# Scratch target of the Sqrt table warm-up on the scalar engine ahead of the second feed-forward block

A Trainium2 kernel in raw Bass, reviewed for correctness before it was run.

## The reference

~~~python
import jax, jax.numpy as jnp
from jax import lax
import numpy as np
D_MODEL = 1024
BATCH = 1
SEQ = 512
DEPTH = 1
DEC_BATCH = 8
DEC_SEQ = 4
PAST_LEN = 4096
PAGE_SIZE = 128
S5_WIDTH = D_MODEL // 2
S5_GROUP = 16
S5_GROUPS = S5_WIDTH // S5_GROUP
S5_STATE = 64
MLA_HEADS = 8
QK_NOPE = 64
QK_ROPE = 32
V_DIM = 64
Q_LORA = 384
KV_LORA = 256
ROPE_BASE = 10000.0
Q_BLOCK = 128
D_FF = 2816
NORM_EPS = 1e-6
IN_WIDTH = S5_WIDTH + Q_LORA + KV_LORA + QK_ROPE + 2 * D_MODEL
SPLITS = (S5_WIDTH, S5_WIDTH + Q_LORA, S5_WIDTH + Q_LORA + KV_LORA,
          S5_WIDTH + Q_LORA + KV_LORA + QK_ROPE, S5_WIDTH + Q_LORA + KV_LORA + QK_ROPE + D_MODEL)
kernel_name = "hybrid_s5_mla_macaron_step"
def _rms(x, g):
    xf = x.astype(jnp.float32)
    inv = lax.rsqrt(jnp.mean(xf * xf, axis=-1, keepdims=True) + NORM_EPS)
    return (xf * inv * g.astype(jnp.float32)).astype(x.dtype)
def _swiglu(x, w_gate, w_up, w_down):
    return (jax.nn.silu(x @ w_gate) * (x @ w_up)) @ w_down
def _rope_angles(pos):
    inv_freq = 1.0 / (ROPE_BASE ** (jnp.arange(0, QK_ROPE, 2, dtype=jnp.float32) / QK_ROPE))
    ang = pos.astype(jnp.float32)[:, None] * inv_freq[None, :]
    return jnp.cos(ang), jnp.sin(ang)
def _apply_rope(x, cos, sin):
    xf = x.astype(jnp.float32)
    x1, x2 = xf[..., :QK_ROPE // 2], xf[..., QK_ROPE // 2:]
    return jnp.concatenate([x1 * cos - x2 * sin, x1 * sin + x2 * cos], axis=-1).astype(x.dtype)
def _cplx_combine(e1, e2):
    a1r, a1i, b1r, b1i = e1
    a2r, a2i, b2r, b2i = e2
    return (a2r * a1r - a2i * a1i,
            a2r * a1i + a2i * a1r,
            a2r * b1r - a2i * b1i + b2r,
            a2r * b1i + a2i * b1r + b2i)
def _s5(u, h0_re, h0_im, a_re, a_im, log_dt, b_re, b_im, c_re, c_im, d_skip):
    f32 = jnp.float32
    bsz, L, _ = u.shape
    uf = u.astype(f32).reshape(bsz, L, S5_GROUPS, S5_GROUP)
    lam_re, lam_im = a_re.astype(f32), a_im.astype(f32)
    dt = jnp.exp(log_dt.astype(f32))[:, None]
    mag = jnp.exp(lam_re * dt)
    ab_re, ab_im = mag * jnp.cos(lam_im * dt), mag * jnp.sin(lam_im * dt)
    den = lam_re * lam_re + lam_im * lam_im
    num_re, num_im = ab_re - 1.0, ab_im
    k_re = (num_re * lam_re + num_im * lam_im) / den
    k_im = (num_im * lam_re - num_re * lam_im) / den
    bu_re = jnp.einsum('blgh,gph->blgp', uf, b_re.astype(f32))
    bu_im = jnp.einsum('blgh,gph->blgp', uf, b_im.astype(f32))
    x_re = k_re * bu_re - k_im * bu_im
    x_im = k_re * bu_im + k_im * bu_re
    h0r, h0i = h0_re.astype(f32), h0_im.astype(f32)
    x_re = x_re.at[:, 0].add(ab_re * h0r - ab_im * h0i)
    x_im = x_im.at[:, 0].add(ab_re * h0i + ab_im * h0r)
    a_seq_re = jnp.broadcast_to(ab_re, x_re.shape)
    a_seq_im = jnp.broadcast_to(ab_im, x_re.shape)
    _, _, h_re, h_im = lax.associative_scan(_cplx_combine, (a_seq_re, a_seq_im, x_re, x_im), axis=1)
    y = (jnp.einsum('blgp,ghp->blgh', h_re, c_re.astype(f32))
         - jnp.einsum('blgp,ghp->blgh', h_im, c_im.astype(f32))
         + d_skip.astype(f32) * uf)
    return y.reshape(bsz, L, S5_WIDTH).astype(u.dtype), h_re[:, -1], h_im[:, -1]
def _mla_attend_prompt(q_lat, q_rope, ckv, krope):
    bsz, L, H, C = q_lat.shape
    n_blk = L // Q_BLOCK
    scale = (QK_NOPE + QK_ROPE) ** -0.5
    k_pos = jnp.arange(L)
    def block(args):
        i, ql, qr = args
        s = (jnp.einsum('bqhc,bkc->bhqk', ql, ckv)
             + jnp.einsum('bqhr,bkr->bhqk', qr, krope)).astype(jnp.float32) * scale
        q_pos = i * Q_BLOCK + jnp.arange(Q_BLOCK)
        s = jnp.where(k_pos[None, :] <= q_pos[:, None], s, -jnp.inf)
        p = jax.nn.softmax(s, axis=-1).astype(ckv.dtype)
        return jnp.einsum('bhqk,bkc->bqhc', p, ckv)
    ql = jnp.moveaxis(q_lat.reshape(bsz, n_blk, Q_BLOCK, H, C), 1, 0)
    qr = jnp.moveaxis(q_rope.reshape(bsz, n_blk, Q_BLOCK, H, QK_ROPE), 1, 0)
    o = lax.map(block, (jnp.arange(n_blk), ql, qr))
    return jnp.moveaxis(o, 0, 1).reshape(bsz, L, H, C)
def _mla_attend_sample(q_lat, q_rope, ckv_new, krope_new, ckv_past, krope_past):
    T = q_lat.shape[1]
    P = ckv_past.shape[1]
    scale = (QK_NOPE + QK_ROPE) ** -0.5
    s_past = (jnp.einsum('bqhc,bkc->bhqk', q_lat, ckv_past)
              + jnp.einsum('bqhr,bkr->bhqk', q_rope, krope_past)).astype(jnp.float32)
    s_new = (jnp.einsum('bqhc,bkc->bhqk', q_lat, ckv_new)
             + jnp.einsum('bqhr,bkr->bhqk', q_rope, krope_new)).astype(jnp.float32)
    s_new = jnp.where(jnp.tril(jnp.ones((T, T), dtype=bool)), s_new, -jnp.inf)
    p = jax.nn.softmax(jnp.concatenate([s_past, s_new], axis=-1) * scale, axis=-1).astype(ckv_new.dtype)
    return (jnp.einsum('bhqk,bkc->bqhc', p[..., :P], ckv_past)
            + jnp.einsum('bhqk,bkc->bqhc', p[..., P:], ckv_new))
def _mixer(u, pos, h0_re, h0_im, ckv_past, krope_past, p):
    bsz, L, _ = u.shape
    proj = u @ p['w_in']
    a_in, c_q, c_kv, k_r, g_a, g_b = jnp.split(proj, SPLITS, axis=-1)
    ys, hT_re, hT_im = _s5(a_in, h0_re, h0_im, p['s5_a_re'], p['s5_a_im'], p['s5_log_dt'],
                           p['s5_b_re'], p['s5_b_im'], p['s5_c_re'], p['s5_c_im'], p['s5_d'])
    z = jax.nn.gelu(ys)
    y_a = (z * jax.nn.sigmoid(z @ p['w_glu'] + p['b_glu'])) @ p['w_a_out']
    cos, sin = _rope_angles(pos)
    ckv = _rms(c_kv, p['g_kv'])
    krope = _apply_rope(k_r, cos, sin)
    q = jnp.einsum('blc,chd->blhd', _rms(c_q, p['g_q']), p['w_uq'])
    q_nope = q[..., :QK_NOPE]
    q_rope = _apply_rope(q[..., QK_NOPE:], cos[:, None, :], sin[:, None, :])
    q_lat = jnp.einsum('blhd,chd->blhc', q_nope, p['w_uk'])
    if ckv_past is None:
        o_lat = _mla_attend_prompt(q_lat, q_rope, ckv, krope)
    else:
        o_lat = _mla_attend_sample(q_lat, q_rope, ckv, krope, ckv_past, krope_past)
    o = jnp.einsum('blhc,chd->blhd', o_lat, p['w_uv']).reshape(bsz, L, MLA_HEADS * V_DIM)
    y_b = o @ p['w_b_out']
    merged = jax.nn.sigmoid(g_a) * y_a + jax.nn.sigmoid(g_b) * y_b
    return merged @ p['w_out'], ckv, krope, hT_re, hT_im
def _layer(h, pos, h0_re, h0_im, ckv_past, krope_past, p):
    h = h + 0.5 * _swiglu(_rms(h, p['g_ffn1']), p['w_ffn1_gate'], p['w_ffn1_up'], p['w_ffn1_down'])
    mix, ckv, krope, hT_re, hT_im = _mixer(_rms(h, p['g_mix']), pos, h0_re, h0_im, ckv_past, krope_past, p)
    h = h + mix
    h = h + 0.5 * _swiglu(_rms(h, p['g_ffn2']), p['w_ffn2_gate'], p['w_ffn2_up'], p['w_ffn2_down'])
    return h, (ckv, krope, hT_re, hT_im)
def _trunk(x, pos, h0_re, h0_im, cache_latent, cache_k_rope, page_table, params, g_final):
    h = x
    outs = []
    for l in range(DEPTH):
        p = jax.tree_util.tree_map(lambda a: a[l], params)
        if page_table is None:
            ckv_past, krope_past = None, None
        else:
            nb, npg = page_table.shape
            ckv_past = cache_latent[l, page_table].reshape(nb, npg * PAGE_SIZE, KV_LORA)
            krope_past = cache_k_rope[l, page_table].reshape(nb, npg * PAGE_SIZE, QK_ROPE)
        h, st = _layer(h, pos, h0_re[l], h0_im[l], ckv_past, krope_past, p)
        outs.append(st)
    ckv = jnp.stack([o[0] for o in outs])
    krope = jnp.stack([o[1] for o in outs])
    s_re = jnp.stack([o[2] for o in outs])
    s_im = jnp.stack([o[3] for o in outs])
    return _rms(h, g_final), ckv, krope, s_re, s_im
def setup_inputs(seed: int = 0) -> dict:
    key = jax.random.key(seed)
    ks = jax.random.split(key, 40)
    f32 = jnp.float32
    n_pages = PAST_LEN // PAGE_SIZE
    n_used = DEC_BATCH * n_pages
    n_pool = (n_used * 5) // 4
    Dp = DEPTH
    def nrm(k, shape, scale):
        return jax.random.normal(k, shape, f32) * scale
    def gain(k, shape):
        return 1.0 + 0.05 * jax.random.normal(k, shape, f32)
    page_table = jax.random.permutation(ks[0], n_pool)[:n_used].reshape(DEC_BATCH, n_pages).astype(jnp.int32)
    n_idx = jnp.arange(S5_STATE, dtype=f32)
    return {
        "x_prompt": nrm(ks[1], (BATCH, SEQ, D_MODEL), 1.0),
        "x_sample": nrm(ks[2], (DEC_BATCH, DEC_SEQ, D_MODEL), 1.0),
        "cache_latent": nrm(ks[3], (Dp, n_pool, PAGE_SIZE, KV_LORA), 1.0),
        "cache_k_rope": nrm(ks[4], (Dp, n_pool, PAGE_SIZE, QK_ROPE), 1.0),
        "state_ssm_re": nrm(ks[5], (Dp, DEC_BATCH, S5_GROUPS, S5_STATE), 0.1),
        "state_ssm_im": nrm(ks[6], (Dp, DEC_BATCH, S5_GROUPS, S5_STATE), 0.1),
        "page_table": page_table,
        "g_ffn1": gain(ks[7], (Dp, D_MODEL)),
        "w_ffn1_gate": nrm(ks[8], (Dp, D_MODEL, D_FF), D_MODEL ** -0.5),
        "w_ffn1_up": nrm(ks[9], (Dp, D_MODEL, D_FF), D_MODEL ** -0.5),
        "w_ffn1_down": nrm(ks[10], (Dp, D_FF, D_MODEL), D_FF ** -0.5),
        "g_mix": gain(ks[11], (Dp, D_MODEL)),
        "w_in": nrm(ks[12], (Dp, D_MODEL, IN_WIDTH), D_MODEL ** -0.5),
        "s5_a_re": -0.5 + 0.01 * jax.random.normal(ks[13], (Dp, S5_GROUPS, S5_STATE), f32),
        "s5_a_im": jnp.pi * n_idx + 0.01 * jax.random.normal(ks[14], (Dp, S5_GROUPS, S5_STATE), f32),
        "s5_log_dt": jax.random.uniform(ks[15], (Dp, S5_GROUPS), f32, minval=float(np.log(0.001)), maxval=float(np.log(0.1))),
        "s5_b_re": nrm(ks[16], (Dp, S5_GROUPS, S5_STATE, S5_GROUP), (2.0 * S5_GROUP) ** -0.5),
        "s5_b_im": nrm(ks[17], (Dp, S5_GROUPS, S5_STATE, S5_GROUP), (2.0 * S5_GROUP) ** -0.5),
        "s5_c_re": nrm(ks[18], (Dp, S5_GROUPS, S5_GROUP, S5_STATE), (2.0 * S5_STATE) ** -0.5),
        "s5_c_im": nrm(ks[19], (Dp, S5_GROUPS, S5_GROUP, S5_STATE), (2.0 * S5_STATE) ** -0.5),
        "s5_d": nrm(ks[20], (Dp, S5_GROUPS, S5_GROUP), 1.0),
        "w_glu": nrm(ks[21], (Dp, S5_WIDTH, S5_WIDTH), S5_WIDTH ** -0.5),
        "b_glu": nrm(ks[22], (Dp, S5_WIDTH), 0.01),
        "w_a_out": nrm(ks[23], (Dp, S5_WIDTH, D_MODEL), S5_WIDTH ** -0.5),
        "g_q": gain(ks[24], (Dp, Q_LORA)),
        "w_uq": nrm(ks[25], (Dp, Q_LORA, MLA_HEADS, QK_NOPE + QK_ROPE), Q_LORA ** -0.5),
        "g_kv": gain(ks[26], (Dp, KV_LORA)),
        "w_uk": nrm(ks[27], (Dp, KV_LORA, MLA_HEADS, QK_NOPE), KV_LORA ** -0.5),
        "w_uv": nrm(ks[28], (Dp, KV_LORA, MLA_HEADS, V_DIM), KV_LORA ** -0.5),
        "w_b_out": nrm(ks[29], (Dp, MLA_HEADS * V_DIM, D_MODEL), (MLA_HEADS * V_DIM) ** -0.5),
        "w_out": nrm(ks[30], (Dp, D_MODEL, D_MODEL), D_MODEL ** -0.5),
        "g_ffn2": gain(ks[31], (Dp, D_MODEL)),
        "w_ffn2_gate": nrm(ks[32], (Dp, D_MODEL, D_FF), D_MODEL ** -0.5),
        "w_ffn2_up": nrm(ks[33], (Dp, D_MODEL, D_FF), D_MODEL ** -0.5),
        "w_ffn2_down": nrm(ks[34], (Dp, D_FF, D_MODEL), D_FF ** -0.5),
        "g_final": gain(ks[35], (D_MODEL,)),
    }
def reference(x_prompt, x_sample, cache_latent, cache_k_rope, state_ssm_re, state_ssm_im, page_table,
              g_ffn1, w_ffn1_gate, w_ffn1_up, w_ffn1_down, g_mix, w_in,
              s5_a_re, s5_a_im, s5_log_dt, s5_b_re, s5_b_im, s5_c_re, s5_c_im, s5_d,
              w_glu, b_glu, w_a_out, g_q, w_uq, g_kv, w_uk, w_uv, w_b_out, w_out,
              g_ffn2, w_ffn2_gate, w_ffn2_up, w_ffn2_down, g_final):
    params = {
        'g_ffn1': g_ffn1, 'w_ffn1_gate': w_ffn1_gate, 'w_ffn1_up': w_ffn1_up, 'w_ffn1_down': w_ffn1_down,
        'g_mix': g_mix, 'w_in': w_in,
        's5_a_re': s5_a_re, 's5_a_im': s5_a_im, 's5_log_dt': s5_log_dt,
        's5_b_re': s5_b_re, 's5_b_im': s5_b_im, 's5_c_re': s5_c_re, 's5_c_im': s5_c_im, 's5_d': s5_d,
        'w_glu': w_glu, 'b_glu': b_glu, 'w_a_out': w_a_out,
        'g_q': g_q, 'w_uq': w_uq, 'g_kv': g_kv, 'w_uk': w_uk, 'w_uv': w_uv, 'w_b_out': w_b_out,
        'w_out': w_out,
        'g_ffn2': g_ffn2, 'w_ffn2_gate': w_ffn2_gate, 'w_ffn2_up': w_ffn2_up, 'w_ffn2_down': w_ffn2_down,
    }
    bsz, L, _ = x_prompt.shape
    zeros_state = jnp.zeros((DEPTH, bsz, S5_GROUPS, S5_STATE), jnp.float32)
    pos_prompt = jnp.arange(L)
    y_prompt, ckv_prompt, krope_prompt, ssm_re_prompt, ssm_im_prompt = _trunk(
        x_prompt, pos_prompt, zeros_state, zeros_state, None, None, None, params, g_final)
    pos_sample = PAST_LEN + jnp.arange(x_sample.shape[1])
    y_sample, ckv_sample, krope_sample, ssm_re_sample, ssm_im_sample = _trunk(
        x_sample, pos_sample, state_ssm_re, state_ssm_im, cache_latent, cache_k_rope, page_table, params, g_final)
    return (y_prompt, y_sample, ckv_prompt, krope_prompt, ckv_sample, krope_sample,
            ssm_re_prompt, ssm_im_prompt, ssm_re_sample, ssm_im_sample)
_drawn_inputs = setup_inputs
def setup_inputs(seed=0):
    import zlib
    import numpy as np
    out = dict(_drawn_inputs(seed))
    spreads = {}
    factors = {'cache_latent': 4.133,
     'cache_k_rope': 7.579,
     's5_a_re': 14.898,
     's5_c_re': 4.683,
     's5_c_im': 4.68,
     'b_glu': 56.16,
     'g_q': 8.0,
     'g_ffn2': 2.891}
    for name, (base, spread) in spreads.items():
        noise = np.random.default_rng([zlib.crc32(name.encode()), seed]).standard_normal(out[name].shape)
        drawn = base * np.exp(spread * noise) if base else spread * noise
        out[name] = __import__('jax').numpy.asarray(drawn.astype(out[name].dtype))
    for name, factor in factors.items():
        out[name] = (out[name] * factor).astype(out[name].dtype)
    return out
~~~

## The kernel before

This version failed with a data race:

~~~text
RaceCondition: Single-core race (core 0)
WRITE(m_rms_83) without proper synchronization with prior op WRITE(m_rms_83) which is Activation instruction #499, but this WRITE is only synchronized with Activation instructions through #496.
Prior Instruction I-4291 : ACT Activation out=[dt.float32@m_rms_83_set:[[544, 128], [1, 1]]] in=[dt.float32@lane_70_set+1:[[2, 128], [1, 1]], 0, 1, 0] func=ActivationFunctionType.Sqrt 
Current Instruction I-4293 : ACT Activation wait:S[ss_done]>=5 out=[dt.float32@m_rms_83_set:[[544, 128], [1, 544]]] in=[dt.float32@e_set:[[2048, 128], [512, 2], [1, 272]], dt.float32@lane_70_set+1:[[2, 128], [1, 1]], 0.0009765625, 0] func=ActivationFunctionType.Sqrt  update:S[rms_done]++1
~~~

Parts that the change does not touch are left out, as marked.

~~~python
import math
import numpy as np
import concourse.bass as bass
from concourse import mybir
FP = mybir.dt.float32
FR = mybir.dt.float32r
U32 = mybir.dt.uint32
I32 = mybir.dt.int32
ALU = mybir.AluOpType
ACT = mybir.ActivationFunctionType
AX = mybir.AxisListType
P = 128
D_MODEL, SEQ, DEC_BATCH, DEC_SEQ = 1024, 512, 8, 4
NEW = DEC_BATCH * DEC_SEQ
TOK = SEQ + NEW
HALF = TOK // 2
KC = D_MODEL // P
D_FF = 2816
BLOCKS = (6, 6, 6, 4)
NB = len(BLOCKS)
HEAD = 2
NLAST = BLOCKS[-1]
S5_WIDTH, S5_GROUP, S5_GROUPS, S5_STATE = 512, 16, 32, 64
UC = S5_WIDTH // P
ST = S5_GROUPS * S5_STATE // P
CH = DEC_SEQ
NCH = SEQ // CH
NC = TOK // CH
SEG = NCH
H, NOPE, ROPE, VD = 8, 64, 32, 64
Q_LORA, KV_LORA = 384, 256
QC, LC = Q_LORA // P, KV_LORA // P
PAGE, N_PAGES = 128, 32
HT = H * DEC_SEQ
GRP = 4
UNIT = 8
UJ = UNIT // GRP
UPB = N_PAGES // UNIT
UNITS = DEC_BATCH * UPB
RING = 20
SCALE = float(np.float32((NOPE + ROPE) ** -0.5))
EPS = 1e-6
MASKED = -1e30
WCH = 8
NRAW = 4
ROUND = 1.5 * 2.0 ** 23
TWO_PI = (6.28125, float(np.float32(2 * math.pi - 6.28125)),
          float(np.float32(2 * math.pi - 6.28125 - float(np.float32(2 * math.pi - 6.28125)))))
PI = 3.1415925
def build(nc, a):
# ... lines 51 to 63 left out
    POOL = a["kv_src"].shape[0]
# ... lines 65 to 83 left out
    G_KV = 4 * KC
    G_Q = G_KV + LC
    DSKIP = G_Q + QC
    BGLU = DSKIP + UC
# ... lines 88 to 95 left out
    gidx32 = new("gidx32", [UNITS * UJ], I32)
    lane = new("lane", [2])
    stat = new("stat", [5, DEC_BATCH * (UPB + 1)])
    astat = new("astat", [3, 4 * H])
    (ARE, AIM, LDT, DT, MAG, TH, NTURN, SINT, SHALF, COST, MAG4, DEN, TA, TB, NR, TC) = range(16)
    RX, RT, RH = 2 * KC * T4, 8 * T4, 2 * max(BLOCKS) * T4
    RS = (2 * ST * SEG + CH * 2 * UC * P + (CH + 1) * 2 * ST * 32 + UC * CH * 32) * 4
    rx, rt, rs, rh = region(RX), region(RT), region(RS), region(RH)
    rw = cursor[0]
    RW = 229344 - rw
# ... lines 106 to 117 left out
    m_sum = inside("m_sum", [TOK], FP, rt, 2 * T4, RT)
    rms = inside("m_rms", [TOK], FP, rt, 3 * T4, RT)
    x7_hi = inside("x7_hi", [7, KC // 2, HALF], FR, rs, 0, RS + RH)
    x7_lo = inside("x7_lo", [7, KC // 2, HALF], FR, rs, 7 * 2 * T4, RS + RH)
    tail = rs + 7 * 4 * T4
    TAIL = 229344 - tail
# ... lines 124 to 135 left out
    NSL = len(sl)
    hv = inside("hv", [8, HALF], FP, rt, 4 * T4, RT)
    x_t1 = inside("x_t1", [KC // 2, HALF], FP, rt, 4 * T4 + 3 * T4 // 2, RT)
    KW = 4
    NWR, NWS = 11, 8
# ... lines 141 to 148 left out
    LAST = (0, P, HALF - P)
# ... lines 150 to 178 left out
    ktrig = at("ktrig", [TOK], FP, h_at + T4)
    rkv = rms
    rq = inside("rq", [TOK], FP, rt, 4 * T4, RT)
    trigq = inside("trigq", [TOK], FP, rt, 5 * T4, RT)
# ... lines 183 to 198 left out
    NKR = len(kr)
    p_n = at("p_n", [2, UJ * PAGE], FP, raw_at + 12288)
    pt_n = at("pt_n", [2, UJ * P], FP, raw_at + 14336)
    NKV = 3
# ... lines 203 to 215 left out
    NG = 3
    gate_m = inside("gate_m", [NG, TOK], FP, rw, 8192, RW)
    NA = NG + 2
# ... lines 219 to 236 left out
    h_kept = nc.dram_tensor("h_kept", [P, KC, TOK], FP, kind="Internal").ap()
    gates = nc.dram_tensor("gates", [2 * KC, P, TOK], FP, kind="Internal").ap()
    e = nc.alloc_psum_tensor("e", [P, 4, 512], FP)
    d = nc.alloc_psum_tensor("d", [P, 2, 2, 512], FP)
    GU = [2 * n for n in BLOCKS]
    MIX = ("u0", "u1", "c0", "c1", "c2", "g0", "u2", "u3", "g1", "r", "v0", "g2", "v1", "g3")
    NGP = 4
    S_MIX = 2 * D_FF // P + NB * KC
    S_Q = S_MIX + len(MIX)
    S_G = S_Q + H // 2
    S_GLU = S_G + 2 * KC - NGP
    S_A = S_GLU + UC // 2
    S_B = S_A + KC // 2
    S_OUT = S_B + KC // 2
    S_FFN2 = S_OUT + KC
    T_Q = S_MIX + len(MIX)
    T_B = T_Q + H
    T_OUT = T_B + KC
    T_FFN2 = T_OUT + KC
    E_LAST = T_FFN2 + 2 * HEAD
# ... lines 257 to 263 left out
    NU = len(UNITS2)
    UNIT_OF = {j: n for n, j in enumerate(UNITS2)}
    ORDER = []
# ... lines 267 to 269 left out
    NP = len(ORDER)
    T_LAST = T_FFN2 + 2 * HEAD + NP
    AT = {x: k for k, x in enumerate(ORDER)}
    KIND = {"P1": 0, "P2": 1, "P3": 2, "P5": 3, "P6": 4, "P7": 5, "P4": 6}
    X_ORDER = (0, 5, 4, 3, 1, 2, 6)
# ... lines 275 to 278 left out
    HELD = {"A11": (0, 5), "X": (1, 6), "A12": (2, 7), "A22": (3, 9, 10), "Y": (4, 8)}
    FROM = {"P1": "A11", "P2": "A12", "P7": "X", "P6": "A11", "P3": "A12", "P4": "A22", "P5": "Y"}
    READ = {"A11": (0, 0), "A12": (0, 1), "A22": (1, 1), "X": (0, 0), "Y": (1, 0)}
    ADDED = {"X": (1, 0), "Y": (1, 1)}
    LAST_READ = {"A11": "P6", "A12": "P3", "X": "P7", "A22": "P4", "Y": "P5"}
    LAST_HELD = (("X", NU), ("A11", NU), ("A22", NU), ("Y", NU), ("X", NU + 1), ("A12", NU), ("A11", NU + 1), ("A22", NU + 1))
# ... lines 285 to 324 left out
    NQ = (sum(BLOCKS) - NLAST) // 2
    SUMS_AT, HI_AT, LO_AT = ({hidden_steps(q)[i]: q for q in range(NQ)} for i in range(3))
    assert len(SUMS_AT) == len(HI_AT) == len(LO_AT) == NQ and len(set(BLOCKS[:-1])) == 1
    L_FREE = AT["P4", UNIT_OF["d", (NB - 2, KC // 2 - 1)]]
    L_THIRD = AT["P5", NU - 1]
    W_IN = {"r": 0, "v0": 1, "v1": 2, "c0": 3, "c1": 4, "c2": 5, "u0": 6, "u1": 7, "u2": 8, "u3": 9}
    J_GLU = 2 * (2 * KC - NGP)
    J_A = J_GLU + 2 * UC
    JOBS = J_A + 2 * KC
    Y_BANK = (2, 2, 2, 0)
# ... lines 335 to 346 left out
    J_POST = J_A + 8
# ... lines 348 to 409 left out
    LAST_FREE = (1, 2, 5, 6, 7, 8, 9, 10)
# ... lines 411 to 427 left out
    sem = {n: nc.alloc_semaphore(n) for n in sem_names}
    LATER = {"slu": ("silu_done", sum(BLOCKS)), "mul": ("hid_done", sum(BLOCKS)), "h7h": ("hidh_done", sum(BLOCKS)), "h7l": ("hidl_done", sum(BLOCKS)),
# ... lines 430 to 436 left out
    WR_IN = ([("unit_in%d" % i, 16 * UNIT * len(range(i, UNITS, NKV))) for i in range(NKV)] +
             [("x_in%d" % i, 16) for i in range(4)] +
             [("raw_in%d" % i, 16 * raw_count(S_FFN2 + i)) for i in range(NRAW)])
    S = type("Sems", (), sem)
# ... lines 441 to 443 left out
    def _(sp):
# ... lines 445 to 467 left out
        load(ones[:, :], a["ones"], S.ones_in)
        load(lane[:, :], a["lane"], S.ones_in)
        slot(2, a["w_gu1"][2], 8, free=False)
        slot(3, a["w_gu1"][3], 8, free=False)
# ... lines 472 to 641 left out
    def _(act):
# ... lines 643 to 658 left out
        def root(norm, bank, width):
            act.wait_ge(S.ss_done, norm + 1)
            nc.scalar.activation(halves(rms[:, :]), e[:, bank:bank + 2, 0:HALF], ACT.Sqrt,
                                 bias=lane[:, 1:2], scale=1.0 / width).then_inc(S.rms_done, 1)
        def s5_parameters(m):
            if m == 0:
# ... lines 665 to 674 left out
        def last_root(x):
            act.wait_ge(S.ss_done, N_FIN + 1 + x)
            nc.scalar.activation(t_rms[:, x, :], e[:, 0, 3 * x:3 * x + 3], ACT.Sqrt, bias=lane[:, 1:2],
                                 scale=1.0 / D_MODEL).then_inc(S.rms_done, 1)
        def last_down(t):
# ... lines 680 to 692 left out
        def ffn(norm, g_next, norm_next):
            s, t, f = 0, 0, 0
            for b, nb in enumerate(BLOCKS):
# ... lines 696 to 725 left out
                s, t = s + KC, t + KC
            nc.scalar.activation(silu[:, 0, 0:1], lane[:, 1:2], ACT.Sqrt)
        def part_hi(k):
            if k >= NP + KC:
# ... lines 730 to 774 left out
        def ffn2():
# ... lines 776 to 811 left out
            for k, (typ, n) in enumerate(ORDER):
# ... lines 813 to 824 left out
                if k == L_THIRD:
                    last_hidden_hi(2)
            nc.scalar.activation(stat[:, 0, 0:1], lane[:, 1:2], ACT.Sqrt)
            last_hidden_hi(3)
            last_down(E_LAST)
        X_PARTS = ((0, 1), (1, 2), (2, 4), (4, 6), (6, 8))
        for i, (c0, c1) in enumerate(X_PARTS):
            nc.scalar.dma_start(h[:, c0:c1, :], a["x"][:, c0:c1, :]).then_inc(sem["x_in%d" % i], 16)
        act.wait_ge(S.root_cell, 1)
        nc.scalar.activation(silu[:, 0, 0:1], silu[:, 0, 0:1], ACT.Sqrt)
        act.wait_ge(S.gains_in, 16)
        for k in range(KC):
            for i, (c0, c1) in enumerate(X_PARTS):
                if k == c0:
                    act.wait_ge(sem["x_in%d" % i], 16)
            scaled_hi(x_hi[:, k, :], h[:, k, :], G_FFN1 + k)
            if k == 0:
                act.wait_ge(S.raw_first, 16)
                nc.scalar.copy(w_hi[:, 0, 0:4, :], raw[:, 0, 0:4, :]).then_inc(S.hi_first, 1)
            if k == 2:
                act.wait_ge(S.raw_in0, 16)
                nc.scalar.copy(w_hi[:, 0, 4:8, :], raw[:, 0, 4:8, :]).then_inc(S.hi_done, 1)
        split_hi(1, None)
        for k in range(KC):
            square(N_FFN1, k, h[:, k, :])
        act.wait_ge(S.ones_in, 32)
        ffn(N_FFN1, G_MIX, N_MIX)
        def scan_out(c):
            act.wait_ge(S.y_pe, c + 1)
            b = Y_BANK[c]
            nc.scalar.copy(z[:, c, :].rearrange("p (k b s) -> p k b s", b=2, s=2),
                           e[:, b:b + 2, 0:HALF].rearrange("p b (s k) -> p k b s", s=2)).then_inc(S.y_out, 1)
        def gate_keep(g, t):
            act.wait_ge(S.evac, t + 1)
            nc.scalar.dma_start(gates[g], gbuf[:, g % 2, :]).then_inc(sem["gp_out%d" % (g % 2)], 16)
        def latent_square(norm, k, t, src):
            act.wait_ge(S.evac, t + 1)
            square(norm, k, src)
        for i, m in enumerate(MIX):
            t = S_MIX + i
            split_hi(t + 2, t + 1)
            if m == "u0":
                root(N_MIX, 0, D_MODEL)
                nc.scalar.activation(trigq[:, :], trig[:, :], ACT.Copy, scale=SCALE).then_inc(S.trig_done, 1)
            if m == "c0":
                latent_square(N_Q, 0, t, cq[:, 0, :])
            if m == "c1":
                latent_square(N_Q, 1, t, cq[:, 1, :])
            if m == "c2":
                latent_square(N_Q, 2, t, cq[:, 2, :])
            if m == "g0":
                gate_keep(0, t)
                root(N_Q, 0, Q_LORA)
            if m == "g1":
                gate_keep(1, t)
            if m == "r":
                act.wait_ge(S.x_pe, UC)
                for k in range(QC):
                    act.wait_ge(S.cqs_done, k + 1)
                    nc.scalar.copy(cq_hi[:, k, :], cq[:, k, :]).then_inc(S.cqh_done, 1)
            if m == "v0":
                latent_square(N_KV, 0, t, ckv[:, 0, :])
                scan_out(0)
            if m == "g2":
                gate_keep(2, t)
                scan_out(1)
            if m == "v1":
                latent_square(N_KV, 1, t, ckv[:, 1, :])
                scan_out(2)
            if m == "g3":
                gate_keep(3, t)
        root(N_KV, 0, KV_LORA)
        for hd in range(H):
            t = T_Q + hd
            if hd % 2 == 1:
                split_hi(S_Q + hd // 2 + 2, t + 1)
            act.wait_ge(S.tile_done, t + 1)
            if hd == 2 or hd == 3:
                act.wait_ge(sem["gp_out%d" % (hd % 2)], 16 * (NGP // 2))
            if hd == 4:
                act.wait_ge(S.in_done, UC)
            nc.scalar.activation(halves(q[0:NOPE, hd, :]), d[0:NOPE, t % 2, :, 0:HALF], ACT.Copy, scale=SCALE).then_inc(S.qn_done, 1)
            if hd == 0:
                scan_out(3)
        for c in range(UC):
            act.wait_ge(S.y_out, c + 1)
            nc.scalar.activation(z[:, c, :], z[:, c, :], ACT.Gelu_apprx_tanh).then_inc(S.z_done, 1)
        nc.scalar.activation(stat[:, 3, 0:1], lane[:, 1:2], ACT.Exp)
        for k in range(4):
            act.wait_ge(S.vp_pe, k + 1)
            nc.scalar.copy(v_p[:, k, :], d[:, k // 2, k % 2, :]).then_inc(S.vp_done, 1)
        act.wait_ge(S.new_nm, 1)
        nc.scalar.activation(s_new[0:HT, :], s_new[0:HT, :], ACT.Exp).then_inc(S.new_exp, 1)
        nc.scalar.copy(ident_r[:, :], ident[:, :])
        nc.scalar.copy(causal_r[:, :], causal[:, :])
        for x in range(3):
            ins = nc.scalar.copy(k_h[x][NOPE:NOPE + ROPE, :], krope[NOPE:NOPE + ROPE, 0:SEQ])
        ins.then_inc(S.krope_cp, 1)
        def unit_exp(v):
            c = column(v)
            act.wait_ge(S.un_nm, v + 1)
            if v >= 2:
                act.wait_ge(S.un_t, v - 1)
            nc.scalar.activation(p_n[:, v % 2, :], e[:, v % 2, 0:UJ * PAGE], ACT.Exp, bias=stat[:, 0, c:c + 1],
                                 accum_out=stat[:, 1, c:c + 1]).then_inc(S.un_exp, 1)
            nc.scalar.activation(stat[:, 3, c:c + 1], stat[:, 2, c:c + 1], ACT.Exp)
        def unit_turned(v):
            act.wait_ge(S.un_t, v + 1)
            if v >= 2:
                act.wait_ge(S.un_pv, v - 1)
            nc.scalar.copy(pt_n[:, v % 2, :], e[:, 2, 0:UJ * P]).then_inc(S.un_pt, 1)
        def turned(n):
            act.wait_ge(S.t_pe, n + 1)
            if n >= 2:
                act.wait_ge(S.o_pe, n - 1)
            w = (n % 4 + 1) * P
            nc.scalar.copy(pt_p[:, n % 2, 0:w], d[:, 1, 0, 0:w]).then_inc(S.pt_done, 1)
        def branch_gate(r):
            if r < KC:
                act.wait_ge(sem["gate_in%d" % (r % NA)], 16 * (r // NA + 1))
                nc.scalar.activation(branch_place(r), branch_place(r), ACT.Tanh, scale=0.5).then_inc(S.gate_done, 1)
            else:
                m = r - KC
                act.wait_ge(sem["gate_b_in%d" % (m // 2)], 32)
                nc.scalar.activation(gate_b[m // 4][:, m % 4, :], gate_b[m // 4][:, m % 4, :], ACT.Tanh, scale=0.5).then_inc(S.gate_done, 1)
        def job_end(k):
            if k < J_GLU and k % 2 == 1:
                act.wait_ge(S.hj_evac, k + 1)
                i = NGP + k // 2
                nc.scalar.dma_start(gates[i], gate_m[:, i % NG, :]).then_inc(sem["gate_out%d" % (i % NG)], 16)
            if J_GLU <= k < J_A and k % 2 == 1:
                i = (k - J_GLU) // 2
                b = (2 * KC + i) % NG
                act.wait_ge(S.hj_evac, k + 1)
                nc.scalar.activation(gate_m[:, b, :], gate_m[:, b, :], ACT.Tanh, scale=0.5).then_inc(S.glu_act, 1)
            if ends_slot(k):
                split_hi(job_slot(k) + 2, k + 1, sem_free=S.hj_done)
        job_end(0)
        job_end(1)
        def glu_product(i):
            act.wait_ge(S.zg_done, i + 1)
            nc.scalar.activation(g_hi[:, i, :], z[:, i, :], ACT.Copy, scale=0.5).then_inc(S.gh_done, 1)
        for n in range(4 * H):
            unit_exp(n)
            w = (n % 4 + 1) * P
            act.wait_ge(S.nm_done, n + 1)
            if n >= 2:
                act.wait_ge(S.t_pe, n - 1)
            nc.scalar.activation(p_p[:, n % 2, 0:w], d[:, 0, n % 2, 0:w], ACT.Exp, bias=astat[:, 0, n:n + 1],
                                 accum_out=astat[:, 1, n:n + 1]).then_inc(S.exp_done, 1)
            unit_turned(n)
            if n >= 1:
                turned(n - 1)
            if n >= 28:
                branch_gate(n - 28)
            for k in jobs(n):
                job_end(k)
            if n == 21:
                act.wait_ge(S.hj_done, J_GLU)
                for k in range(UC):
                    nc.scalar.copy(z_hi[:, k, :], z[:, k, :]).then_inc(S.zh_done, 1)
            if 24 <= n < 28:
                glu_product(n - 24)
        branch_gate(4)
        branch_gate(5)
        turned(4 * H - 1)
        job_end(J_POST)
        job_end(J_POST + 1)
        act.wait_ge(S.comb_dve, 3)
        nc.scalar.activation(s5p[:, TA, 0:8], s5p[:, TB, 0:8], ACT.Exp).then_inc(S.c_f, 1)
        branch_gate(6)
        job_end(J_POST + 2)
        job_end(J_POST + 3)
        branch_gate(7)
        act.wait_ge(S.o_done, H)
        act.wait_ge(S.un_pv, UNITS)
        nc.scalar.copy(o_hi[:, :, 0:SEQ], o_t[:, :, 0:SEQ]).then_inc(S.oh_done, 1)
        job_end(J_POST + 4)
        job_end(J_POST + 5)
        for m in range(3):
            branch_gate(KC + m)
        act.wait_ge(S.comb_dve, 7)
        nc.scalar.copy(o_hi[:, :, SEQ:TOK], o_t[:, :, SEQ:TOK]).then_inc(S.oh_done, 1)
        job_end(J_POST + 6)
        job_end(J_POST + 7)
        act.wait_ge(S.kept, 32)
        def merged_hi(m):
            act.wait_ge(S.merged_done, m + 1)
            nc.scalar.activation(m_hi[:, m, :], merged[:, m % 2, :], ACT.Copy, scale=0.5).then_inc(S.mh_done, 1)
        for m in range(KC):
            if 3 <= m + 2 < KC:
                branch_gate(KC + m + 2)
            if m % 2 == 1:
                split_next(S_B + m // 2 + 2)
            if m >= 1:
                merged_hi(m - 1)
        merged_hi(KC - 1)
        for m in range(KC):
            split_hi(S_OUT + m + 2, T_OUT + m + 1, n=8)
            act.wait_ge(S.evac, T_OUT + m + 1)
            square(N_FFN2, m, h[:, m, :])
            pair = 2 * (m // (KC // 2))
            nc.scalar.activation(xn[:, pair:pair + 2, m % (KC // 2), :], halves(h[:, m, :]), ACT.Copy, scale=gains[:, G_FFN2 + m:G_FFN2 + m + 1])
            scaled_hi(x_hi[:, m, :], h[:, m, :], G_FFN2 + m)
            if m >= KC - 3:
                part_hi(m - KC + 3)
        part_hi(3)
        nc.scalar.activation(rms[:, 0:1], lane[:, 1:2], ACT.Sqrt)
        ffn2()
    @block.gpsimd
    def _(pool):
        own = [0]
        def link(ins):
            own[0] += 1
            ins.then_inc(S.pool_own, 1)
            pool.wait_ge(S.pool_own, own[0])
        def last_squares():
            n = 0
            for x in range(2):
                for m in range(1, KC - 1):
                    pool.wait_ge(S.sq_done, SQ0[N_FIN] + KC * x + m + 1)
                    if m >= 2:
                        pool.wait_ge(S.sum_done, SUM0[N_FIN] + n)
                    n += 1
                    nc.gpsimd.tensor_tensor(f_sum[:, x, :], f_sq[:, 0, :] if m == 1 else f_sum[:, x, :],
                                            f_sq[:, m, :], ALU.add).then_inc(S.sum_done, 1)
        def add_squares(norm, n):
            if norm:
                pool.wait_ge(S.ss_done, norm)
            for k in range(1, n):
                pool.wait_ge(S.sq_done, SQ0[norm] + k + 1)
                if k >= 2:
                    pool.wait_ge(S.sum_done, SUM0[norm] + k - 1)
                nc.gpsimd.tensor_tensor(m_sum[:, :], m_sq[:, 0, :] if k == 1 else m_sum[:, :],
                                        m_sq[:, k % 2, :], ALU.add).then_inc(S.sum_done, 1)
        def ffn():
            t, f = 0, 0
            for b, nb in enumerate(BLOCKS):
                def chunk(j, i):
                    pool.wait_ge(S.silu_done, f + j + 1 + 2 * i)
                    pool.wait_ge(S.evac, t + 2 * j + 2 + 4 * i)
                    nc.gpsimd.tensor_tensor(hid[:, j, :], silu[:, j, :], up[:, j, :], ALU.mult).then_inc(S.hid_done, 1)
                    pool.wait_ge(S.hidh_done, f + j + 1 + 2 * i)
                    nc.gpsimd.tensor_tensor(hid_lo[:, 2 * i + j, :], hid[:, j, :],
                                            hid_hi[:, 2 * i + j, :].bitcast(FP), ALU.subtract).then_inc(S.hidl_done, 1)
                with pool.Fori(0, nb // 2 - (b == NB - 1)) as i:
                    for j in range(2):
                        chunk(j, i)
                if b == NB - 1:
                    chunk(0, nb // 2 - 1)
                t, f = t + 2 * nb + KC, f + nb
                if b == 0:
                    phase_base()
                    phase_table(1, SEG // 2)
                if b == 1:
                    phase_table(SEG // 2, SEG)
                    input_weights()
                if b == 2:
                    output_weights()
                if b == NB - 1:
                    add_squares(N_MIX, KC)
        def add_block(n, x):
            pool.wait_ge(*landed(n, x))
            pool.dma_start(wide(n, x), weight_block(n, *ADDED[x]).rearrange("p (c n) -> p c n", n=P), accum_op=ALU.add
                           ).then_inc(sem["acc_%s%d" % (x.lower(), n % 2)], 16)
        def ffn2():
            def hidden(j):
                pool.wait_ge(*after("slu", j + 1))
                if j >= HEAD:
                    n = UNIT_OF["g", j]
                    pool.wait_ge(*after("c12", n + 1))
                    pool.wait_ge(*after("c21", n + 1))
                else:
                    pool.wait_ge(S.evac, T_FFN2 + 2 * j + 2)
                q = j // 2
                if q >= 1:
                    pool.wait_ge(*after("h7l", 2 * min(q, NQ)))
                if q > NQ:
                    pool.wait_ge(*after("h7l", 2 * NQ + 1 + j % 2))
                nc.gpsimd.tensor_tensor(hv[:, 1:3, :] if j % 2 else hv[:, 0:8:7, :], halves(sl[j % NSL][:, :]), halves(upb[j % NSL][:, :]),
                                        ALU.mult).then_inc(S.mul, 1)
            for n, x in ((0, "Y"), (1, "X"), (1, "Y")):
                add_block(n, x)
            for j in range(HEAD):
                hidden(j)
            for n in range(-1, NU):
                if 2 <= n + 2 < NU:
                    add_block(n + 2, "X")
                if 2 <= n + 2 < NU:
                    add_block(n + 2, "Y")
                if n >= 1 and not dense(n - 1):
                    hidden(pair_of(n - 1))
            last_squares()
        def phase_base():
            pool.wait_ge(S.s5_dve, 3)
            nc.gpsimd.memset(tcos[:, :, 0:1], 1.0)
            nc.gpsimd.memset(tsin[:, :, 0:1], 0.0)
            nc.gpsimd.tensor_copy(s5e[:, 0, 0, :], s5p[:, COST, :])
            link(nc.gpsimd.tensor_copy(s5e[:, 0, 1, :], s5p[:, SINT, :]))
            for m in range(CH.bit_length() - 1 + SEG.bit_length() - 2):
                nc.gpsimd.tensor_tensor(t_tmp[:, 0, 0:ST], s5e[:, m, 0, :], s5e[:, m, 0, :], ALU.mult)
                nc.gpsimd.tensor_tensor(t_tmp[:, 1, 0:ST], s5e[:, m, 1, :], s5e[:, m, 1, :], ALU.mult)
                link(nc.gpsimd.tensor_tensor(t_tmp[:, 2, 0:ST], s5e[:, m, 0, :], s5e[:, m, 1, :], ALU.mult))
                nc.gpsimd.tensor_tensor(s5e[:, m + 1, 0, :], t_tmp[:, 0, 0:ST], t_tmp[:, 1, 0:ST], ALU.subtract)
                link(nc.gpsimd.tensor_tensor(s5e[:, m + 1, 1, :], t_tmp[:, 2, 0:ST], t_tmp[:, 2, 0:ST], ALU.add))
        def phase_table(first, end):
            w = first
            while w < end:
                m = w.bit_length() - 1 + CH.bit_length() - 1
                js = min(ST, 256 // w)
                for j in range(0, ST, js):
                    c, s = (s5e[:, m, x, j:j + js].rearrange("p (j o) -> p j o", o=1).to_broadcast([P, js, w]) for x in range(2))
                    t0, t1, t2, t3 = (t_tmp[:, i, 0:js * w].rearrange("p (j o) -> p j o", o=w) for i in range(4))
                    tc, ts = tcos[:, j:j + js, 0:w], tsin[:, j:j + js, 0:w]
                    nc.gpsimd.tensor_tensor(t0, tc, c, ALU.mult)
                    nc.gpsimd.tensor_tensor(t1, ts, s, ALU.mult)
                    nc.gpsimd.tensor_tensor(t2, tc, s, ALU.mult)
                    link(nc.gpsimd.tensor_tensor(t3, ts, c, ALU.mult))
                    nc.gpsimd.tensor_tensor(tcos[:, j:j + js, w:2 * w], t0, t1, ALU.subtract)
                    link(nc.gpsimd.tensor_tensor(tsin[:, j:j + js, w:2 * w], t2, t3, ALU.add))
                w *= 2
        def input_weights():
            tr, ti = (w_tmp[:, x, :].rearrange("p (c n) -> p c n", n=P) for x in range(2))
            for p in range(CH):
                pool.wait_ge(S.w_mul, p + 1)
                wr, wi = w_in5[:, :, p, 0, :], w_in5[:, :, p, 1, :]
                nc.gpsimd.tensor_tensor(wr, wr, tr, ALU.subtract)
                nc.gpsimd.tensor_tensor(wi, wi, ti, ALU.add).then_inc(S.w_add, 1)
        def output_weights():
            pool.wait_ge(S.s5_act, 3)
            pool.wait_ge(S.s5_dve, 4)
            for p in range(1, CH + 1):
                ar, ai = (apow[:, p, x, :].rearrange("p (j o) -> p j o", o=1).to_broadcast([P, ST, 32]) for x in range(2))
                nc.gpsimd.tensor_tensor(c_pow[:, p, 0], c_pow[:, 0, 0], ar, ALU.mult)
                nc.gpsimd.tensor_tensor(c_pow[:, p, 1], c_pow[:, 0, 1], ar, ALU.mult)
                nc.gpsimd.tensor_tensor(cp_tmp[:, 0], c_pow[:, 0, 1], ai, ALU.mult)
                link(nc.gpsimd.tensor_tensor(cp_tmp[:, 1], c_pow[:, 0, 0], ai, ALU.mult))
                nc.gpsimd.tensor_tensor(c_pow[:, p, 0], c_pow[:, p, 0], cp_tmp[:, 0], ALU.add)
                ins = nc.gpsimd.tensor_tensor(c_pow[:, p, 1], c_pow[:, p, 1], cp_tmp[:, 1], ALU.subtract)
                if p < CH:
                    link(ins)
            ins.then_inc(S.cp_done, 1)
        nc.gpsimd.memset(silu[:, 0, 0:1], 1.0).then_inc(S.root_cell, 1)
        ffn()
        def rope_sum(hd):
            pool.wait_ge(S.evac, T_Q + hd + 1)
            nc.gpsimd.tensor_tensor(q[NOPE:NOPE + ROPE, hd, :], qparts[NOPE:NOPE + ROPE, hd % 2, 0, :], qparts[NOPE:NOPE + ROPE, hd % 2, 1, :],
                                    ALU.add).then_inc(S.q_done, 1)
        pool.wait_ge(S.kmat_done, 1)
        nc.gpsimd.memset(hprev[:, :, :, :, 0:1], 0.0).then_inc(S.hprev_zero, 1)
        add_squares(N_Q, QC)
        pool.wait_ge(S.evac, S_MIX + MIX.index("r") + 1)
        nc.gpsimd.tensor_tensor(ktrig[:, :], kraw[:, :], trig[:, :], ALU.mult).then_inc(S.ktrig_done, 1)
        add_squares(N_KV, LC)
        for hd in range(H):
            if hd == 2 or hd == 3:
                pool.wait_ge(sem["gp_out%d" % (hd % 2)], 16 * (NGP // 2))
            if hd == 4:
                pool.wait_ge(S.in_done, UC)
            rope_sum(hd)
        pool.wait_ge(S.q_done, H)
        ar, ai = (apow[:, CH, x, :].rearrange("p (j o) -> p j o", o=1).to_broadcast([P, ST, DEC_BATCH]) for x in range(2))
        pool.wait_ge(S.fwd_done, UC)
        pool.wait_ge(S.y_pe, UC)
        nc.gpsimd.tensor_tensor(n_tmp[:, 0], n_h0[:, 0], ar, ALU.mult)
        nc.gpsimd.tensor_tensor(n_tmp[:, 1], n_h0[:, 1], ai, ALU.mult)
        nc.gpsimd.tensor_tensor(n_tmp[:, 2], n_h0[:, 1], ar, ALU.mult)
        link(nc.gpsimd.tensor_tensor(n_tmp[:, 3], n_h0[:, 0], ai, ALU.mult))
        nc.gpsimd.tensor_tensor(n_tmp[:, 0], n_tmp[:, 0], n_tmp[:, 1], ALU.subtract)
        link(nc.gpsimd.tensor_tensor(n_tmp[:, 2], n_tmp[:, 2], n_tmp[:, 3], ALU.add))
        nc.gpsimd.tensor_tensor(n_last[:, 0], n_last[:, 0], n_tmp[:, 0], ALU.add)
        nc.gpsimd.tensor_tensor(n_last[:, 1], n_last[:, 1], n_tmp[:, 2], ALU.add).then_inc(S.ns_done, 1)
        pool.wait_ge(S.qlat_pe, 1)
        nc.gpsimd.memset(o_n[:, :, :], 0.0).then_inc(S.o_clear, 1)
        pool.wait_ge(S.idx_done, 1)
        pool.wait_ge(S.lo_done, S_G - 2)
        for v in range(UNITS):
            if v >= NKR:
                pool.wait_ge(S.un_pe, v - NKR + 1)
            for j in range(UJ):
                n = v * UJ + j
                nc.gpsimd.indirect_dma_start(kr[v % NKR][:, j, :], None, a["kr_src"],
                                             bass.IndirectOffsetOnAxis(ap=gidx32[:, n:n + 1].bitcast(U32), axis=0)
                                             ).then_inc(sem["rope_in%d" % (v % NKR)], 16)
        for m in range(KC - 1):
            pool.wait_ge(S.evac, T_B + m + 1)
            if m >= 2:
                pool.wait_ge(S.m_ready, m - 1)
            nc.gpsimd.tensor_tensor(merged[:, m % 2, :], a_part[:, m, :], b_part[:, m % 2, :], ALU.add).then_inc(S.merged_done, 1)
        add_block(0, "X")
        add_squares(N_FFN2, KC)
        ffn2()
    @block.vector
    def _(dve):
        own = [0]
        def link(ins):
            own[0] += 1
            ins.then_inc(S.dve_own, 1)
            dve.wait_ge(S.dve_own, own[0])
        def split_lo(s, i=0, n=None):
            n = slot_chunks(s) if n is None else n
            dve.wait_ge(S.hi_done, s + 1 + 4 * i)
            nc.vector.tensor_tensor(w_lo[:, s % 2, 0:n, :], raw[:, raw_pos(s), 0:n, :],
# ... lines 1228 to 1232 left out
        def inverse(norm, dst, link_it=True):
            dve.wait_ge(S.rms_done, norm + 1)
            ins = nc.vector.reciprocal(dst[:, :], rms[:, :])
            if link_it:
                link(ins)
# ... lines 1238 to 1400 left out
        def ffn2():
# ... lines 1402 to 1407 left out
            for x in range(2):
                ins = nc.vector.reciprocal(last_half(rstd[:, :], x), last_half(rms[:, :], x))
            link(ins)
            evacuate(0)
# ... lines 1412 to 1472 left out
        def s5_parameters(m):
            A = [apow[:, 1, x, :] for x in range(2)]
            if m == 0:
# ... lines 1476 to 1480 left out
                nc.vector.tensor_scalar(pt_sb[0:1, :], pt_sb[0:1, :], 0, POOL - 1, ALU.max, ALU.min)
                nc.vector.tensor_scalar(gidx32[:, :], gidx[:, :], float(ROPE), lane[:, 0:1], ALU.mult, ALU.add).then_inc(S.idx_done, 1)
            if m == 1:
                link(nc.vector.tensor_scalar(p(NTURN), p(TH), 1.0 / (2 * math.pi), ROUND, ALU.mult, ALU.add))
# ... lines 1485 to 1705 left out
        def unit_max(v):
            c = column(v)
            one, before = slice(c, c + 1), slice(c - 1, c)
            dve.wait_ge(S.un_pe, v + 1)
            link(nc.vector.tensor_reduce(stat[:, 2, one], e[:, v % 2, 0:UJ * PAGE], AX.X, ALU.max, negate=True))
            link(nc.vector.tensor_tensor(stat[:, 0, one], stat[:, 2, one], stat[:, 0, before], ALU.min))
            nc.vector.tensor_tensor(stat[:, 2, one], stat[:, 0, one], stat[:, 0, before], ALU.subtract).then_inc(S.un_nm, 1)
        def unit_add(v):
            c, b = column(v), v // UPB
            one, before = slice(c, c + 1), slice(c - 1, c)
            dve.wait_ge(S.un_pv, v + 1)
            nc.vector.scalar_tensor_tensor(out=stat[:, 4, one], in0=stat[:, 4, before], scalar=stat[:, 3, one],
                                           in1=stat[:, 1, one], op0=ALU.mult, op1=ALU.add)
            nc.vector.scalar_tensor_tensor(out=o_n[:, b, :], in0=o_n[:, b, :], scalar=stat[:, 3, one],
                                           in1=e[:, 2, 0:KV_LORA], op0=ALU.mult, op1=ALU.add).then_inc(S.un_o, 1)
        def keys(hd):
# ... lines 1722 to 1744 left out
        def next_lo(k):
            if ends_slot(k):
                split_lo(job_slot(k) + 2)
        nc.vector.memset(stat[:, 0, 0::UPB + 1], -MASKED)
        nc.vector.memset(stat[:, 4, 0::UPB + 1], 0.0)
        dve.wait_ge(S.mask_in, 16)
        dve.wait_ge(S.new_pe, 1)
        by_batch = s_new[0:HT, :].rearrange("p (b n) -> p b n", b=DEC_BATCH)
        link(nc.vector.tensor_tensor(s_new[0:HT, :], e[0:HT, 2, 0:DEC_BATCH * NEW], newmask[0:HT, :], ALU.add))
        link(nc.vector.tensor_reduce(stat[0:HT, 0, 0::UPB + 1], by_batch, AX.X, ALU.max, negate=True))
        nm = stat[0:HT, 0, 0::UPB + 1].rearrange("p (b o) -> p b o", o=1).to_broadcast([HT, DEC_BATCH, NEW])
        nc.vector.tensor_tensor(by_batch, by_batch, nm, ALU.add).then_inc(S.new_nm, 1)
        nc.vector.tensor_copy(v_new[0:NEW, :], e[0:NEW, 2, 256:256 + KV_LORA]).then_inc(S.new_sb, 1)
# ... lines 1758 to 1760 left out
        dve.wait_ge(S.new_exp, 1)
        nc.vector.tensor_reduce(stat[0:HT, 4, 0::UPB + 1], by_batch, AX.X, ALU.add)
        keys(0)
        dve.wait_ge(S.o_clear, 1)
# ... lines 1765 to 1829 left out
        last = slice(UPB, None, UPB + 1)
        nc.vector.tensor_scalar(s5p[:, NR, 0:8], stat[:, 0, last], -1.0, None, ALU.mult).then_inc(S.comb_dve, 1)
        job_out(J_POST)
        behind(4 * H - 1)
# ... lines 1834 to 1842 left out
        dve.wait_ge(S.c_f, 1)
        nc.vector.tensor_tensor(s5p[:, TB, 8:16], s5p[:, TA, 0:8], stat[:, 4, last], ALU.mult).then_inc(S.comb_dve, 1)
        job_out(J_POST + 3)
        dve.wait_ge(S.comb_pe, 3)
# ... lines 1847 to 2371 left out
def laid_out(i):
# ... lines 2373 to 2427 left out
    pos = np.concatenate([np.arange(SEQ), np.tile(PAST_LEN + np.arange(DEC_SEQ), DEC_BATCH)]).astype(f32)
# ... lines 2429 to 2435 left out
    out["ropesum"] = np.tile(np.eye(ROPE, dtype=f32), (P // ROPE, P // ROPE))
    out["groupsum"] = np.tile(np.eye(HT, dtype=f32), (GRP, GRP))
    out["lane"] = np.stack([np.arange(P) % ROPE, np.full(P, EPS)], 1).astype(f32)
    row_t = np.arange(HT) % DEC_SEQ
    bt = np.arange(NEW)
# ... lines 2441 to 2443 left out
PAST_LEN, ROPE_BASE = 4096, 10000.0
_OUTS = {"y_out": (P, KC, TOK), "ckv_out": (P, LC, TOK), "krope_out": (ROPE, TOK), "ssm_p": (P, 2, ST), "ssm_s": (P, 2, ST, DEC_BATCH)}
def kernel(**inputs):
# ... lines 2447 to 2450 left out
    a = {k: nc.dram_tensor(k, v.shape, mybir.dt.from_np(v.dtype), kind="ExternalInput").ap() for k, v in arrays.items()}
    for k, shape in _OUTS.items():
        a[k] = nc.dram_tensor(k, shape, FP, kind="ExternalOutput").ap()
# ... lines 2454 to 2465 left out
~~~

## The change

Before the second feed-forward block the scalar engine runs a one-column Sqrt, so that the Sqrt table is already loaded when the real root of the mean square is needed. The result of that activation is never used. The change sends it to a cell of `stat`, the attention statistics buffer, which is finished with by then. The following `root` in `ffn2()` then writes `rms` with no earlier unordered write of the same bytes.

~~~diff
--- before.py
+++ after.py
@@ -1028,9 +1028,9 @@
             scaled_hi(x_hi[:, m, :], h[:, m, :], G_FFN2 + m)
             if m >= KC - 3:
                 part_hi(m - KC + 3)
         part_hi(3)
-        nc.scalar.activation(rms[:, 0:1], lane[:, 1:2], ACT.Sqrt)
+        nc.scalar.activation(stat[:, 0, 0:1], lane[:, 1:2], ACT.Sqrt)
         ffn2()
     @block.gpsimd
     def _(pool):
         own = [0]
~~~

## The check

The check is the build for the chip, then a run in the instruction-level simulator with its race detector on. The run must end, and the outputs must be finite and agree with the reference within bounds. The ways it can end:

A. it passes
B. a data race: two accesses to the same memory (SBUF, PSUM or DRAM) that nothing orders, a PSUM bank conflict among them
C. a semaphore race: a wait that different increments can meet, or an increment or clear that is not ordered with a wait and can change what the wait sees
D. deadlock or hang: instructions wait on each other for ever, whether the build finds the cycle, the simulator stops, or the run times out
E. NaN or inf turns up in an output or on the way
F. wrong values: finite, but they differ from the reference by more than the check allows
G. a read of memory that was never written or still holds another tile's data, or an access out of bounds
H. the build refuses the kernel: no space, an operand or instruction that the hardware rules do not allow, or a check of the builder such as low-precision accumulation
I. the chip stops the program with an error

## The review, before the run

**The reported race.** Activation #499 wrote `rms[:, 0:1]`. The `root` that followed wrote all 544 columns after waiting only for `S.ss_done >= 5`. That wait reaches ACT through #496, via the squares or another path, so #499 was not covered. With the warm-up writing `stat[:, 0, 0:1]`, no `rms` write is left between the earlier norms and this root.

Other hazards on `rms` look closed. In the old run the warm-up itself wrote column 0 of `rms` and was not reported, so earlier accesses to that column, including its use as `rkv`, were already ordered. The root comes later on ACT with one more wait.

**The new target against earlier users.** `stat` is made with `new("stat", [5, ...])`. It is not one of the `inside`/`at` overlays, and no overlay in the printed code is placed on it. Its rows have 8 * (4 + 1) = 40 columns. The accesses to row 0, column 0 are:
- DVE writes: `memset(stat[:, 0, 0::UPB + 1], -MASKED)`, then the `tensor_reduce` into `stat[0:HT, 0, 0::UPB + 1]`.
- DVE reads: the `nm` broadcast, then `unit_max(0)` through `before`, which is column 0 if `column(0)` is 1.

All of these run early in attention. `unit_exp(0)` on ACT waits for `S.un_nm >= 1`, which is incremented by the last instruction of `unit_max(0)`. ACT later waits for `S.evac >= T_OUT + 8` before reaching the warm-up. Both the read-before-write and the write-after-write pairs with DVE are therefore ordered.

**Live values.** The cell starts batch 0's running maximum and must not be disturbed while that is in use. The combine reads `stat[:, 0, last]`, with `last = slice(UPB, None, UPB + 1)`, so columns 4, 9, … 39. `unit_exp` reads `stat[:, 0, c:c+1]` for unit columns. ACT waited for `S.un_pv >= UNITS` and `S.comb_dve >= 7` well before the warm-up, so no attention value can be lost.

**The new target against ACT's own writes.** The other ACT writes to `stat` are rows 1 and 3 (`accum_out`, the rescale factors and the Exp warm-up at `stat[:, 3, 0:1]`). None overlaps row 0.

The doubtful pair is the second Sqrt warm-up near the end of `ffn2()`, which writes the same `stat[:, 0, 0:1]`. Same-engine order is not enough for this detector, as the old report shows. Here there is a long round trip:
- The root after the first warm-up increments `S.rms_done`.
- DVE's `ffn2` takes `reciprocal` of `rms` and then runs `evacuate(0)`.
- ACT's gate, hidden and down-projection steps depend on those evacuations throughout the `ORDER` loop.

By the second warm-up ACT is ordered past the root, and so past #499. Nothing shown touches the cell afterwards.

**Semaphores.** The edited instruction increments nothing and waits for nothing, before and after. `rms_done` still gets one increment per root, so counts and deadlock behaviour do not change.

**Shapes, dtypes, numerics.** The output is [128, 1] fp32, the same as the input `lane[:, 1:2]`. That input holds EPS and was covered by `act.wait_ge(S.ones_in, 32)` long before. sqrt(1e-6) is finite. The function is still Sqrt; the Trainium skill's page "ScalarE: Activation LUTs" puts a table switch at about 2.7 µs, and the early load is kept. No PSUM bank is touched.

**Least trust.** The place to doubt is the part of `ffn2()` that follows the root: the seven-product block scheme, the `hv` and `x_t1` overlays in the `rt` region, and the late Sqrt warm-up. The failing run stopped at the root, so it gives no evidence about later ordering, and much of that code is not shown. The visible waits there (`landed`, `after`, `S.evac`, `S.sum_done`) are consistent, and the edit does not alter any of them. An independent later race is the main remaining risk.

Chances: A 0.83, B 0.09, C 0.01, D 0.02, E 0.01, F 0.02, G 0.01, H 0.01, I 0.00.

Forecast: A

## The result

The version passed the check. It also gave the right result on a Trainium2 chip.

## Why

**What the earlier run decides.** The failed run names one pair. The first is the Sqrt warm-up, Activation #499, which wrote column 0 of `m_rms` from `lane`. The second is the `root`, which wrote all 544 columns after `wait:S[ss_done]>=5`. That wait covered ACT only through #496. The change moves the first write to other memory and leaves the root and every semaphore alone. With the warm-up gone from `rms`, that pair no longer exists, and the passing run confirms it.

**Why the old pair mattered.** The warm-up left sqrt(1e-6) = 1e-3 in `rms[:, 0:1]`. If it had landed after the root, column 0 would have held that instead of the root mean square. That outcome was not run.

**The new cell against the vector engine.** `stat[:, 0, 0:1]` starts batch 0's running statistic. DVE sets it with `memset(stat[:, 0, 0::UPB + 1], -MASKED)` and the `tensor_reduce` into `stat[0:HT, 0, 0::UPB + 1]`. It reads the cell as `nm` and, if `column(0)` is 1 (its definition is left out), through `before` in `unit_max`. The last instruction of `unit_max(0)` increments `un_nm`, and `unit_exp` on ACT has `act.wait_ge(S.un_nm, v + 1)`. So ACT is past those uses before the attention loop ends, and the warm-up is later still, after `act.wait_ge(S.evac, T_OUT + m + 1)`.

**The values.** `UPB` is 32 / 8 = 4, so the combine's `last = slice(UPB, None, UPB + 1)` takes columns 4, 9, up to 39. Column 0 is not among them. ACT also waited for `S.un_pv` at `UNITS` and `S.comb_dve` at 7 before it reached the warm-up. A cell still in use, such as column 4 of row 0 before the combine had read it, would have corrupted a live maximum.

**The new cell against the second warm-up.** `ffn2()` has, near its end, another `nc.scalar.activation(stat[:, 0, 0:1], lane[:, 1:2], ACT.Sqrt)`, so two ACT writes now share these bytes. The old report shows that the detector does not accept engine order alone for such a pair. Here a round trip appears to lie between them. The root carries `.then_inc(S.rms_done, 1)`, DVE takes the reciprocal of `rms` in its `ffn2` and then calls `evacuate(0)`, and the scalar engine's later steps, mostly left out of the printed code, appear to depend on that work. The report counts ACT progress as a prefix ("through #496"), so order past the root also covers the warm-up before it.

A close slip would have been a scratch cell whose next ACT writer came before any such round trip, which is what `rms` was. The version before the change failed in this way.

**Counts and types.** The edited instruction neither waits nor increments. It stays [128, 1] fp32 in and out, with the same function, so the table warm-up is preserved.

**Not settled.** The waits inside the scalar engine's `ffn2()` are largely left out, so it is inferred from the pass that some wait orders the two warm-ups, and which wait it is stays open. Which semaphore carried ACT's progress to #496 is not shown either. No run shows what the warm-up saves in time.

## On a chip

The simulator's pass means that its detector found no unordered pair; it does not show how two unsynchronised writes on one engine would land on silicon, and the skill page "VectorE: DVE Perf Modes" reports stale same-engine reads measured on trn2. For this version the chip run gave the right result, which agrees with no live value having been overwritten. It says nothing about the order of the two warm-ups, since both write the same value to a cell that no code shown reads afterwards.

## The review in hindsight

The forecast was right. The step that decided it was the search for the other writer of the new cell: "The doubtful pair is the second Sqrt warm-up near the end of `ffn2()`". The review did not rely on both writes being on ACT, and traced a path through `rms_done`, `reciprocal` and `evacuate` back to ACT, though the last leg lies in code that is left out and the review stated it as fact.

Two steps were looser than they read. "That wait reaches ACT through #496, via the squares" gives a path that the report does not state. "Other hazards on `rms` look closed" rests on the old warm-up having passed the detector, which covers only accesses that touch column 0. The root writes all 544 columns, and the old run stopped at its first conflict, so an access to other columns alone was not excluded by that argument. Neither affects the result.

## What to carry to other kernels

When a throwaway result is moved to a new scratch cell, list every writer and reader of that cell on both sides, including other throwaway writes on the same engine. For two writes to the same bytes on the scalar engine, find a wait on that engine that traces back past the first, or an explicit drain between them; the failed run shows that the detector does not take program order there as enough. Check too that no live value is in the cell, by working out the strided columns that later code reads.
